# A change to a kernel

A Trainium2 kernel in raw Bass for eight cores. Each change is traced through the code before it is run; then its result is given, and at the end why.

## The inputs

From the reference program:

~~~python
D_MODEL = 2048
BATCH = 1
SEQ = 256
DEPTH = 1
D_MIX = D_MODEL
D_CONV = D_MIX // 2
CONV_GROUPS = 16
CONV_WIDTH = 3
D_MLSTM = D_MIX - D_CONV
MLSTM_HEADS = 4
MLSTM_HEAD_DIM = D_MLSTM // MLSTM_HEADS
MLSTM_CHUNK = 64
N_KEYS = 128
N_EXPERTS = N_KEYS * N_KEYS
PEER_HEADS = 8
PEER_TOPK = 16
D_KEY = 256
PEER_BLOCK = 128
EPS = 1e-6
D_IN_PROJ = 3 * D_CONV + 4 * D_MLSTM + 2 * MLSTM_HEADS
kernel_name = "hymba_conv_mlstm_peer_layer"
_drawn_inputs = setup_inputs
def setup_inputs(seed: int = 0) -> dict:
    key = jax.random.key(seed)
    ks = jax.random.split(key, 16)
    f32 = jnp.float32
    nrm = lambda k, shape, s: jax.random.normal(k, shape, f32) * s
    x = jax.random.normal(ks[0], (BATCH, SEQ, D_MODEL), f32)
    norm_mix_g = 1.0 + nrm(ks[1], (DEPTH, D_MODEL), 0.02)
    w_in = nrm(ks[2], (DEPTH, D_MODEL, D_IN_PROJ), D_MODEL ** -0.5)
    b_igate = nrm(ks[3], (DEPTH, MLSTM_HEADS), 0.1)
    b_fgate = jnp.linspace(3.0, 6.0, MLSTM_HEADS, dtype=f32)[None, :] + nrm(ks[4], (DEPTH, MLSTM_HEADS), 0.1)
    conv_w = nrm(ks[5], (DEPTH, CONV_WIDTH, D_CONV), CONV_WIDTH ** -0.5)
    mlstm_norm_g = 1.0 + nrm(ks[6], (DEPTH, D_MLSTM), 0.02)
    w_out = nrm(ks[7], (DEPTH, D_MIX, D_MODEL), D_MIX ** -0.5)
    norm_ffn_g = 1.0 + nrm(ks[8], (DEPTH, D_MODEL), 0.02)
    w_query = nrm(ks[9], (DEPTH, D_MODEL, PEER_HEADS * D_KEY), D_MODEL ** -0.5)
    sub_keys_1 = nrm(ks[10], (DEPTH, N_KEYS, D_KEY // 2), (D_KEY // 2) ** -0.5)
    sub_keys_2 = nrm(ks[11], (DEPTH, N_KEYS, D_KEY // 2), (D_KEY // 2) ** -0.5)
    expert_u = nrm(ks[12], (DEPTH, N_EXPERTS, D_MODEL), D_MODEL ** -0.5)
    expert_v = nrm(ks[13], (DEPTH, N_EXPERTS, D_MODEL), PEER_HEADS ** -0.5)
    norm_final_g = 1.0 + nrm(ks[14], (D_MODEL,), 0.02)
    return {"x": x, "norm_mix_g": norm_mix_g, "w_in": w_in, "b_igate": b_igate,
            "b_fgate": b_fgate, "conv_w": conv_w, "mlstm_norm_g": mlstm_norm_g,
            "w_out": w_out, "norm_ffn_g": norm_ffn_g, "w_query": w_query,
            "sub_keys_1": sub_keys_1, "sub_keys_2": sub_keys_2, "expert_u": expert_u,
            "expert_v": expert_v, "norm_final_g": norm_final_g}
def setup_inputs(seed=0):
    import zlib
    import numpy as np
    out = dict(_drawn_inputs(seed))
    spreads = {}
    factors = {'b_igate': 200.0, 'mlstm_norm_g': 11.384, 'norm_final_g': 21.516, 'norm_ffn_g': 11.915}
    for name, (base, spread) in spreads.items():
        noise = np.random.default_rng([zlib.crc32(name.encode()), seed]).standard_normal(out[name].shape)
        drawn = base * np.exp(spread * noise) if base else spread * noise
        out[name] = __import__('jax').numpy.asarray(drawn.astype(out[name].dtype))
    for name, factor in factors.items():
        out[name] = (out[name] * factor).astype(out[name].dtype)
    return out
~~~

## The kernel

This version passes the check below. Parts that the changes do not touch are left out, as marked.

~~~python
from contextlib import ExitStack
import concourse.bass as bass
from concourse import mybir
ALU = mybir.AluOpType
ACT = mybir.ActivationFunctionType
AX_X = mybir.AxisListType.X
F32 = mybir.dt.float32
U32 = mybir.dt.uint32
P = 128
CORES = 8
EPS = 1e-6
LOWEST = -3.4028234663852886e38
FAR = 1e30
EXP_FLOOR = -200.0
T, D = 256, 2048
OWN = T // CORES
C = D // P
UC = C // 2
NH, DH = 4, 256
DC, DM = 1024, 1024
NK, DK = 128, 128
PH, TOPK = 8, 16
HALF = TOPK // 2
BLOCK = D // 4
UW = 2048
MATRICES = (("q", 8), ("k", 8), ("cx", 8), ("cc", 8), ("v", 8), ("cb", 8), ("o", 8), ("out", 16),
            ("query0", 8), ("query1", 8))
FIRST = {}
WEIGHT_TILES = 0
for _name, _n in MATRICES:
    FIRST[_name] = WEIGHT_TILES
    WEIGHT_TILES += _n
SLOTS = 16
IN_FLIGHT = 5
SHARES = 4
NAMED_BANKS = (4, 7, 5, 6)
COUNT_BANK = 6
SPREAD_BANKS = (5, 7)
SMALL = {}
SMALL_W = 0
for _name, _n in (("g_mix", C), ("gate_w", C * 2 * NH), ("b_i", 1), ("b_f", 1), ("start", 1), ("causal", OWN),
                  ("same_token", P), ("taps", 3 * DC // P), ("g_ml", DM // P), ("keys", 2 * NK)):
    SMALL[_name] = slice(SMALL_W, SMALL_W + _n)
    SMALL_W += _n
def hybrid_layer(nc, x, small, gains, weights, expert_u, expert_v, out):
    with ExitStack() as ctx:
        def sb(name, shape, dt=F32):
            return ctx.enter_context(nc.sbuf_tensor(name, shape, dt))
        def sem(name):
            return ctx.enter_context(nc.semaphore(name))
        ring = sb("ring", [P, SLOTS, UW])
        x_nat = sb("x_nat", [P, 2, D])
        xnT = sb("xnT", [P, C, T])
        work = sb("work", [P, 2 * D])
        gate_w = work[:, :].rearrange("p (g k m) -> p g k m", g=2, m=P)
        G = work[:, 0:D]
        GT = work[:, D:2 * D].rearrange("p (k m) -> p k m", m=P)
        sxT = sb("sxT", [P, C, P])
        smalls = sb("smalls", [P, SMALL_W])
# ... lines 60 to 71 left out
        Z, E, LF, F_SUM, A, ONES, VALID = (rows[:, i, :] for i in range(7))
        SEEN_BIAS = rows[:, 3, :]
# ... lines 74 to 87 left out
        X_SQ, X_MS, X_ROOT, X_INV, X_TMP = (col(2 * i, 2) for i in range(5))
        M_MAX, F_OWN, M_T, LIMIT, NQ, DEN = (col(10 + i) for i in range(6))
        SQ, MS, ROOT, INV, TMP, WARM, EPS_COL, TOKEN_AHEAD = (col(16 + i) for i in range(8))
        area = x_nat[:, :, :].rearrange("p a d -> p (a d)")
        taken = [0]
        def after_window(words):
            taken[0] += words
            assert taken[0] <= 2 * D
            return area[:, taken[0] - words:taken[0]]
        pairs = lambda n: after_window(2 * n).rearrange("p (s n) -> p s n", s=2)
        scores, left = pairs(NK), pairs(T)
        cand = after_window(T)
        top_v, top_i, top_f = pairs(TOPK), pairs(TOPK).bitcast(U32), pairs(TOPK)
        best_v, best_i = after_window(TOPK), after_window(TOPK).bitcast(U32)
        half_i, half_f, found = pairs(TOPK).bitcast(U32), pairs(TOPK), pairs(TOPK)
        match = after_window(2 * TOPK * TOPK).rearrange("p (s k a) -> p s k a", s=2, a=TOPK)
        idx_f = pairs(TOPK)
        gate, dots, acts = pairs(TOPK), pairs(TOPK), pairs(TOPK)
        total = after_window(2)
        spread = after_window(2 * TOPK * OWN).rearrange("p (g k t) -> p g k t", g=2, t=OWN)
        idx, v_idx = sb("idx", [P, 2, TOPK], U32), sb("v_idx", [P, 2, TOPK], U32)
        unused, sharers, kept = after_window(TOPK), after_window(TOPK), after_window(TOPK)
        own_spot, count = after_window(TOPK), after_window(TOPK * OWN)
        beyond = pairs(TOPK)
        per_share = lambda: after_window(SHARES * TOPK).rearrange("p (r k) -> p r k", k=TOPK)
        four = lambda n: after_window(n * SHARES).rearrange("p (i r) -> p i r", r=SHARES)
        spot_i, spot_f, key, top_key = after_window(TOPK).bitcast(U32), after_window(TOPK), after_window(TOPK), after_window(HALF)
        share_key, share_i, share_acts, share = four(1), four(3).bitcast(U32), per_share(), four(1)
        alone, share_f, same_key = ([after_window(TOPK) for _ in range(3)], [four(3) for _ in range(3)],
                                    [per_share() for _ in range(3)])
        turned = sxT[:, :, :].rearrange("p k m -> p (k m)")
        named = (turned, work[:, D - TOPK:2 * D - TOPK])
        own_names, named_or_own = work[:, 2 * D - TOPK:2 * D], work[:, D - TOPK:2 * D]
        to_column = [t.rearrange("p (r n) -> p r n", r=SHARES) for t in (turned, work[:, D:2 * D], turned)]
        to_row = [rows[:, 2 * i:2 * i + 2, :].rearrange("p a t -> p (a t)").rearrange("p (r m) -> p r m", m=P)
                  for i in range(2)] + [mixT[:, :, :].rearrange("p c t -> p (c t)").rearrange("p (r m) -> p r m", m=P)]
        products = [xnT[:, i * UC:(i + 1) * UC, :].rearrange("p k t -> p (k t)") for i in range(2)]
        ps = ctx.enter_context(nc.psum_tensor("ps", [P, 8, 512], F32))
        flat = ps[:, :, :].rearrange("p b n -> p (b n)")
        chunks = flat.rearrange("p (k t) -> p k t", t=T)
        x_rep = flat[:, 0:D]
        gathered = [sem(f"gathered{s}") for s in range(SLOTS)]
        landed = [sem(f"landed{s}") for s in range(SLOTS)]
        x_landed = [sem(f"x_landed{a}") for a in range(2)]
        small_landed, gains_landed, out_stored = sem("small_landed"), sem("gains_landed"), sem("out_stored")
        rest_stored = sem("rest_stored")
        constants, own_taken, own_copied = sem("constants"), sem("own_taken"), sem("own_copied")
        gains_spread, gains_copied = sem("gains_spread"), sem("gains_copied")
        tile_used, dotted, summed = sem("tile_used"), sem("dotted"), sem("summed")
        dve_step, warm = sem("dve_step"), sem("warm")
        x_squared, x_mean, x_root, x_inv, xs_dve, xs_act = (
            sem("x_squared"), sem("x_mean"), sem("x_root"), sem("x_inv"), sem("xs_dve"), sem("xs_act"))
        x_turned, xnT_dve, xnT_act = sem("x_turned"), sem("xnT_dve"), sem("xnT_act")
        gate_w_ready, gates_done, gate_act, gate_dve = (
            sem("gate_w_ready"), sem("gates_done"), sem("gate_act"), sem("gate_dve"))
        q_copied, q_turned, qT_ready = sem("q_copied"), sem("q_turned"), sem("qT_ready")
        G_copied, G_turned, GT_ready, S_done, sw_ready, sw_turned, swT_ready = (
            sem("G_copied"), sem("G_turned"), sem("GT_ready"), sem("S_done"), sem("sw_ready"),
            sem("sw_turned"), sem("swT_ready"))
        sx_done, sxT_ready, h_ready, h_squared, h_mean, h_root = (
            sem("sx_done"), sem("sxT_ready"), sem("h_ready"), sem("h_squared"), sem("h_mean"),
            sem("h_root"))
        cx_copied, u_ready, u_turned, uT_ready = (
            sem("cx_copied"), sem("u_ready"), sem("u_turned"), sem("uT_ready"))
        cb_copied, cb_turned, conv_ready = (
            sem("cb_copied"), sem("cb_turned"), sem("conv_ready"))
        o_ready, ml_ready, ml_turned, mix_ready = (
            sem("o_ready"), sem("ml_ready"), sem("ml_turned"), sem("mix_ready"))
        x1_ready, squared, sum_done, root_done, xn2_ready, xn2_turned, xn2T_ready, rep_done = (
            sem("x1_ready"), sem("squared"), sem("sum_done"), sem("root_done"),
            sem("xn2_ready"), sem("xn2_turned"), sem("xn2T_ready"), sem("rep_done"))
        s_done, s_copied, soft_in, soft_out, idx_ready, acts_ready, v_idx_ready, spread_ready = (
            sem("s_done"), sem("s_copied"), sem("soft_in"), sem("soft_out"), sem("idx_ready"), sem("acts_ready"),
            sem("v_idx_ready"), sem("spread_ready"))
        idx_named, names_copied, shares_found, routes_ready, shares_ready, main_ready, mixed = (
            sem("idx_named"), sem("names_copied"), sem("shares_found"), sem("routes_ready"), sem("shares_ready"),
            sem("main_ready"), sem("mixed"))
        spots_known, counted, beyond_ready, apart_ready = (
            sem("spots_known"), sem("counted"), sem("beyond_ready"), sem("apart_ready"))
        y_sum_done, y_root_done, out_ready = (
            sem("y_sum_done"), sem("y_root_done"), sem("out_ready"))
        def slot(n):
            return n % SLOTS
        def wait_landed(eng, n):
            if n < WEIGHT_TILES:
                eng.wait_ge(landed[slot(n)], 16 * (n // SLOTS + 1))
            else:
                eng.wait_ge(gathered[slot(n)], 16 * ((n - WEIGHT_TILES) // SLOTS + 1))
        def u_tile(g, k):
            return WEIGHT_TILES + TOPK * g + k
        def v_tile(g, k):
            return u_tile(g, k) + 2 * TOPK
        def last_of(name):
            return FIRST[name] + dict(MATRICES)[name]
        def free_slot(eng, n):
            before = n - SLOTS
            if before < 0:
                return
            if before < WEIGHT_TILES:
                eng.wait_ge(tile_used, before + 1)
                return
            m = before - WEIGHT_TILES
            if m < 2 * TOPK:
                eng.wait_ge(dotted, m + 1)
            else:
                eng.wait_ge(summed, m - 2 * TOPK + 1)
        with nc.Block() as block:
            @block.sync
            def _(sp):
                for a in range(2):
                    sp.dma_start(x_nat[:, a, :], x[a * P:(a + 1) * P, :]).then_inc(x_landed[a], 16)
                for n in range(WEIGHT_TILES):
                    free_slot(sp, n)
                    sp.dma_start(ring[:, slot(n), :], weights[n]).then_inc(landed[slot(n)], 16)
                sp.wait_ge(out_ready, 1)
                sp.dma_start(out[:, 0:T], x1[:, 0:T]).then_inc(out_stored, 16)
                sp.wait_ge(out_stored, 16)
                sp.wait_ge(rest_stored, 16)
            @block.gpsimd
            def _(pool):
                pool.memset(ident, 0.0).then_inc(constants, 1)
                pool.iota(place[:, :], [[1, T]], base=0, channel_multiplier=0,
                          allow_small_or_imprecise_dtypes=True).then_inc(constants, 1)
                pool.wait_ge(constants, 2)
                pool.affine_select(out=ident, in_=ident, compare_op=ALU.not_equal, fill=1.0, base=0,
                                   pattern=[[-1, P]], channel_multiplier=1).then_inc(constants, 1)
                pool.wait_ge(small_landed, 16)
                for g in range(2):
                    src = part("gate_w").rearrange("p (k n) -> p k n", k=C)[:, :, g * NH:(g + 1) * NH]
                    nc.gpsimd.tensor_copy(gate_w[:, g, :, :].rearrange("p k (h t) -> p k h t", h=NH),
                                          src.unsqueeze(3).broadcast_to([P, C, NH, OWN])).then_inc(gate_w_ready, 1)
                pool.wait_ge(sx_done, 4)
                pool.iota(own_spot, [[P, TOPK]], base=P, channel_multiplier=1,
                          allow_small_or_imprecise_dtypes=True).then_inc(spots_known, 1)
                pool.iota(count, [[1, TOPK * OWN]], base=0, channel_multiplier=0,
                          allow_small_or_imprecise_dtypes=True).then_inc(spots_known, 1)
                for g in range(2):
                    for k in range(TOPK):
                        if k % HALF == 0:
                            pool.wait_ge(idx_ready, 2 * g + k // HALF + 1)
                        n = u_tile(g, k)
                        free_slot(pool, n)
                        if g == 0 and k >= IN_FLIGHT:
                            wait_landed(pool, u_tile(0, k - IN_FLIGHT))
                        pool.indirect_dma_start(
                            ring[:, slot(n), :], None, expert_u,
                            bass.IndirectOffsetOnAxis(ap=idx[:, g, k:k + 1], axis=0))\
                            .then_inc(gathered[slot(n)], 16)
                for g in range(2):
                    pool.wait_ge(v_idx_ready, g + 1)
                    for k in range(TOPK):
                        n = v_tile(g, k)
                        free_slot(pool, n)
                        pool.indirect_dma_start(
                            ring[:, slot(n), :], None, expert_v,
                            bass.IndirectOffsetOnAxis(ap=v_idx[:, g, k:k + 1], axis=0),
                            bounds_check=NK * NK - 1, oob_is_err=False).then_inc(gathered[slot(n)], 16)
            @block.tensor
            def _(pe):
                def weight_tile(n):
                    wait_landed(pe, n)
                    return ring[:, slot(n), :]
                def project(name, lhs, groups, bank):
                    rows_of, width = P // groups, 1024 // groups
                    for i in range(8):
                        w = weight_tile(FIRST[name] + i)
                        for kk in range(2):
                            k = 2 * i + kk
                            for g in range(groups):
                                last = nc.tensor.matmul(
                                    ps[g * rows_of:(g + 1) * rows_of, bank, 0:width], lhs(k, g),
                                    w[:, kk * 1024 + g * width:kk * 1024 + (g + 1) * width],
                                    start=k == 0, stop=k == C - 1)
                        last.then_inc(tile_used, 1)
                own = lambda k, g: xnT[:, k, T - OWN:T]
                own_and_before = lambda k, g: xnT[:, k, T - 64:T]
                pe.wait_ge(constants, 3)
                pe.wait_ge(x_landed[1], 16)
# ... lines 266 to 278 left out
                for g in range(2):
                    for k in range(C):
                        if g == 0 and k % 2 == 0:
                            pe.wait_ge((xnT_dve, xnT_act)[k // 2 % 2], k // 4 * 2 + 2)
                        last = nc.tensor.matmul(ps[:, 0, g * T:(g + 1) * T], gate_w[:, g, k, :], xnT[:, k, :],
                                                start=k == 0, stop=k == C - 1)
                    last.then_inc(gates_done, 1)
# ... lines 286 to 295 left out
                def turn_G(j):
                    pe.wait_ge(G_copied, j + 1)
                    if j >= 2:
                        pe.wait_ge(GT_ready, j - 1)
                    for c in range(4):
                        last = nc.tensor.transpose(ps[:, 2 + j % 2, c * P:(c + 1) * P],
                                                   G[:, j * BLOCK + c * P:j * BLOCK + (c + 1) * P], ident)
                    last.then_inc(G_turned, 1)
# ... lines 304 to 316 left out
                for k in range(C):
                    if k % 4 == 0:
                        pe.wait_ge(GT_ready, k // 4 + 1)
                    last = nc.tensor.matmul(ps[:, 1, 0:T], GT[:, k, :], xnT[:, k, :], start=k == 0, stop=k == C - 1)
                last.then_inc(S_done, 1)
                project("cx", own_and_before, 2, 2)
# ... lines 323 to 368 left out
                for b in range(4):
                    last = nc.tensor.matmul(ps[:, b, :], same_token[b * OWN:(b + 1) * OWN, :],
                                            xn2[b * OWN:(b + 1) * OWN, :], start=True, stop=True)
                last.then_inc(rep_done, 1)
                def name_quarter(g, i):
                    pe.wait_ge(idx_ready, 2 * g + i // 2 + 1)
                    if g == 1:
                        pe.wait_ge(names_copied, i + 1)
                    for k in range(4):
                        last = nc.tensor.matmul(ps[:, NAMED_BANKS[i], k * P:(k + 1) * P],
                                                idx_f[:, g, 4 * i + k:4 * i + k + 1].broadcast_to([P, P]), ident,
                                                start=True, stop=True)
                    last.then_inc(idx_named, 1)
# ... lines 382 to 400 left out
                def main_part(g, start, stop):
                    pe.wait_ge(main_ready, g + 1)
                    return nc.tensor.matmul(ps[:, SPREAD_BANKS[g], :], ident,
                                            spread[:, g, :, :].rearrange("p k t -> p (k t)"), start=start, stop=stop,
                                            skip_group_check=True)
                def shared_part(i, start, stop):
                    pe.wait_ge(shares_ready, i + 1)
                    for r in range(SHARES):
                        last = nc.tensor.matmul(ps[:, SPREAD_BANKS[(i + 1) // 2], :], to_row[i][:, r, :], to_column[i][:, r, :],
                                                start=start and r == 0, stop=stop and r == SHARES - 1,
                                                skip_group_check=True)
                    return last
                def count_sharers(i, start, stop):
                    pe.wait_ge(routes_ready, i + 1)
                    for r in range(SHARES):
                        last = nc.tensor.matmul(ps[:, COUNT_BANK, :], to_row[i][:, r, :], to_column[i][:, r, :],
                                                start=start and r == 0, stop=stop and r == SHARES - 1,
                                                skip_group_check=True)
                    last.then_inc(counted, 1)
# ... lines 420 to 427 left out
                for g in range(2):
                    pe.wait_ge(spread_ready, g + 1)
                    for k in range(TOPK):
                        if g == 0 and k == HALF:
                            shared_part(2, False, False)
                            main_part(1, False, True).then_inc(mixed, 1)
                        v = weight_tile(v_tile(g, k))
                        for b in range(4):
                            last = nc.tensor.matmul(ps[b * OWN:(b + 1) * OWN, 4, :], spread[:, g, k, :],
                                                    v[:, b * BLOCK:(b + 1) * BLOCK], start=False,
                                                    stop=g == 1 and k == TOPK - 1, skip_group_check=True)
                        last.then_inc(summed, 1)
                pe.wait_ge(squared, 2)
# ... lines 441 to 443 left out
            def _(act):
# ... lines 445 to 448 left out
                for a in range(2):
                    act.wait_ge(x_landed[a], 16)
                    nc.scalar.activation(xnT[:, a * UC:(a + 1) * UC, :].rearrange("p k t -> p (k t)"), x_nat[:, a, :], ACT.Square,
                                         accum_out=X_SQ[:, a:a + 1]).then_inc(x_squared, 1)
                act.wait_ge(x_mean, 1)
                nc.scalar.activation(X_ROOT, X_MS, ACT.Sqrt).then_inc(x_root, 1)
                act.wait_ge(x_inv, 1)
                act.wait_ge(own_taken, 1)
                nc.scalar.activation(x_nat[:, 1, :], x_nat[:, 1, :], ACT.Copy, scale=X_INV[:, 1:2]).then_inc(xs_act, 1)
                act.wait_ge(small_landed, 16)
                for k in range(C):
                    if k // 2 % 2 == 1:
                        act.wait_ge(x_turned, k // 2 + 1)
                        nc.scalar.activation(xnT[:, k, :], chunks[:, k, :], ACT.Copy, scale=g_mix[:, k:k + 1])\
                            .then_inc(xnT_act, 1)
                act.wait_ge(gate_dve, 1)
# ... lines 465 to 471 left out
                for i, g in enumerate((g_ffn, g_final)):
                    nc.scalar.activation(g[:, :], ps[:, 2 + i, :], ACT.Copy).then_inc(gains_copied, 1)
                act.wait_ge(tile_used, last_of("q"))
                nc.scalar.activation(q_sb[:, :], ps[:, 1, 0:T], ACT.Copy).then_inc(q_copied, 1)
                for j in range(4):
                    act.wait_ge(tile_used, FIRST["k"] + 2 * (j + 1))
                    nc.scalar.activation(G[:, j * BLOCK:(j + 1) * BLOCK], ps[:, 4 + j, :], ACT.Copy, scale=DH ** -0.5)\
                        .then_inc(G_copied, 1)
                act.wait_ge(sw_turned, 1)
                nc.scalar.activation(swT[:, :, :].rearrange("p a m -> p (a m)"), ps[:, 1, T:2 * T], ACT.Copy)\
                    .then_inc(swT_ready, 1)
                act.wait_ge(tile_used, last_of("cx"))
                nc.scalar.activation(u_nat, ps[:, 2, :], ACT.Copy).then_inc(cx_copied, 1)
                act.wait_ge(u_turned, 1)
                nc.scalar.activation(uT[:, :, :].rearrange("p (b c) t -> p c b t", b=2),
                                     ps[:, 2, :].rearrange("p (c b t) -> p c b t", c=4, b=2), ACT.Copy)\
                    .then_inc(uT_ready, 1)
                act.wait_ge(h_ready, 1)
                nc.scalar.activation(q_sb[:, :], h_sb, ACT.Square, accum_out=SQ).then_inc(h_squared, 1)
                act.wait_ge(h_mean, 1)
                nc.scalar.activation(ROOT, MS, ACT.Sqrt).then_inc(h_root, 1)
                act.wait_ge(tile_used, last_of("cb"))
                nc.scalar.activation(cb_sb, ps[:, 1, 0:T], ACT.Copy).then_inc(cb_copied, 1)
                act.wait_ge(tile_used, last_of("o"))
                nc.scalar.activation(sig_o, ps[:, 3, 0:DH], ACT.Sigmoid).then_inc(o_ready, 1)
                act.wait_ge(o_ready, 1)
                nc.scalar.activation(WARM, WARM, ACT.Sqrt)
                act.wait_ge(x1_ready, 1)
                nc.scalar.activation(xn2, x1, ACT.Square, accum_out=SQ).then_inc(squared, 1)
                act.wait_ge(sum_done, 1)
                nc.scalar.activation(ROOT, ps[:, 5, 0:1], ACT.Sqrt, scale=1.0 / D, bias=EPS_COL).then_inc(root_done, 1)
                def copy_names(g):
                    for i in range(4):
                        act.wait_ge(idx_named, 4 * g + i + 1)
                        nc.scalar.activation(named[g][:, i * BLOCK:(i + 1) * BLOCK], ps[:, NAMED_BANKS[i], :], ACT.Copy)\
                            .then_inc(names_copied, 1)
                def routes(i):
                    act.wait_ge(shares_found, (1, 3, 3)[i])
                    act.wait_ge(spots_known, 2)
                    for r in range(SHARES):
                        nc.scalar.activation(to_row[i][:, r, :], place[:, 0:P], ACT.Abs,
                                             bias=share_f[i][:, 1, r:r + 1]).then_inc(apart_ready, 1)
                        nc.scalar.activation(to_column[i][:, r, :], count, ACT.Abs,
                                             bias=share_f[i][:, 2, r:r + 1]).then_inc(apart_ready, 1)
                    act.wait_ge(apart_ready, 2 * SHARES * (i + 1))
                    nc.scalar.activation(to_row[i], to_row[i], ACT.Relu, scale=-1.0, bias=ONES[:, 0:1])
                    nc.scalar.activation(to_column[i], to_column[i], ACT.Relu, scale=-1.0, bias=ONES[:, 0:1])\
                        .then_inc(routes_ready, 1)
                for g in range(2):
                    act.wait_ge(tile_used, last_of(f"query{g}"))
                    nc.scalar.activation(q_sb[:, :], ps[:, 4 + g, 0:T], ACT.Copy).then_inc(q_copied, 1)
                    act.wait_ge(s_done, g + 1)
                    nc.scalar.activation(scores[:, :, :].rearrange("p s n -> p (s n)"), ps[:, 7 - g, 0:2 * NK], ACT.Copy)\
                        .then_inc(s_copied, 1)
                    if g == 1:
                        copy_names(0)
                    act.wait_ge(soft_in, g + 1)
                    nc.scalar.activation(gate[:, g, :], gate[:, g, :], ACT.Exp).then_inc(soft_out, 1)
                copy_names(1)
                routes(0)
                routes(1)
                for g in range(2):
                    act.wait_ge(dotted, TOPK * (g + 1))
                    nc.scalar.activation(acts[:, g, :], dots[:, g, :], ACT.Gelu).then_inc(acts_ready, 1)
                    act.wait_ge(mixed, g + 1)
                    nc.scalar.activation(spread[:, g, :, :].rearrange("p k t -> p (k t)"), ps[:, SPREAD_BANKS[g], :], ACT.Copy)\
                        .then_inc(spread_ready, 1)
                    if g == 0:
                        routes(2)
                nc.scalar.activation(WARM, WARM, ACT.Sqrt)
                act.wait_ge(summed, 2 * TOPK)
                nc.scalar.activation(xn2, ps[:, 4, :], ACT.Square, accum_out=SQ).then_inc(squared, 1)
                act.wait_ge(y_sum_done, 1)
                nc.scalar.activation(ROOT, ps[:, 5, 0:1], ACT.Sqrt, scale=1.0 / D, bias=EPS_COL).then_inc(y_root_done, 1)
                act.wait_ge(out_ready, 2)
                act.dma_start(out[:, T:], x1[:, T:]).then_inc(rest_stored, 16)
            @block.vector
            def _(dve):
                steps = [0]
                def chain(ins):
                    steps[0] += 1
                    ins.then_inc(dve_step, 1)
                    dve.wait_ge(dve_step, steps[0])
                def inverse_root(ms, root, inv, tmp):
                    chain(nc.vector.reciprocal(inv, root))
                    chain(nc.vector.scalar_tensor_tensor(out=tmp, in0=inv, scalar=-0.5, in1=inv, op0=ALU.mult, op1=ALU.mult))
                    chain(nc.vector.tensor_tensor(tmp, tmp, ms, ALU.mult))
                    chain(nc.vector.scalar_tensor_tensor(out=inv, in0=tmp, scalar=1.5, in1=inv, op0=ALU.add, op1=ALU.mult))
# ... lines 560 to 572 left out
                for k in range(C):
                    if k // 2 % 2 == 0:
                        dve.wait_ge(x_turned, k // 2 + 1)
                        nc.vector.tensor_scalar(xnT[:, k, :], chunks[:, k, :], g_mix[:, k:k + 1], None, ALU.mult)\
                            .then_inc(xnT_dve, 1)
                dve.wait_ge(constants, 2)
# ... lines 579 to 623 left out
                def tap(w, dst):
                    return nc.vector.tensor_tensor(dst, uT[:, :, 30 + w:30 + w + OWN],
                                                   taps[:, w, :].unsqueeze(2).broadcast_to([P, 8, OWN]), ALU.mult)
                dve.wait_ge(uT_ready, 1)
# ... lines 628 to 650 left out
                def inverse_root_of_mean(summed_up, rooted):
                    dve.wait_ge(summed_up, 2)
                    chain(nc.vector.tensor_scalar(MS, ps[:, 7, 0:1], 1.0 / D, EPS, ALU.mult, ALU.add))
                    dve.wait_ge(rooted, 1)
                    chain(nc.vector.reciprocal(INV, ROOT))
                    chain(nc.vector.scalar_tensor_tensor(out=TMP, in0=INV, scalar=MS, in1=INV, op0=ALU.mult, op1=ALU.mult))
                    chain(nc.vector.tensor_scalar(TMP, TMP, -0.5, 1.5, ALU.mult, ALU.add))
# ... lines 658 to 666 left out
                def top8(groups):
                    for src, values, places, _ in groups:
                        last = nc.vector.max(values[:, 0:HALF], src)
                    chain(last)
                    for src, values, places, _ in groups:
                        last = nc.vector.max_index(places[:, 0:HALF], values[:, 0:HALF], src)
                    return last
                def next8(groups):
                    for src, values, _, spare in groups:
                        last = nc.vector.match_replace(spare, values[:, 0:HALF], src, LOWEST)
                    chain(last)
                    for _, values, _, spare in groups:
                        last = nc.vector.max(values[:, HALF:], spare)
                    chain(last)
                    for _, values, places, spare in groups:
                        last = nc.vector.max_index(places[:, HALF:], values[:, HALF:], spare)
                    return last
                def experts_of(g, i):
                    ks = slice(i * HALF, (i + 1) * HALF)
# ... lines 686 to 697 left out
                def query_turned(g):
                    dve.wait_ge(q_turned, g + 2)
                    nc.vector.tensor_copy(qT[:, :, :].rearrange("p c m -> p (c m)"), ps[:, 4 + g, T:2 * T])\
                        .then_inc(qT_ready, 1)
                def choose(g):
                    dve.wait_ge(s_copied, g + 1)
                    by_key = [(scores[:, s, :], top_v[:, s, :], top_i[:, s, :], left[:, s, 0:NK]) for s in range(2)]
                    chain(top8(by_key))
                    chain(next8(by_key))
                    chain(nc.vector.tensor_tensor(cand.rearrange("p (a b) -> p a b", b=TOPK),
                                                  top_v[:, 0, :].unsqueeze(2).broadcast_to([P, TOPK, TOPK]),
                                                  top_v[:, 1, :].unsqueeze(1).broadcast_to([P, TOPK, TOPK]), ALU.add))
                    nc.vector.tensor_copy(top_f, top_i)
                    by_pair = [(cand, best_v, best_i, left[:, 0, :])]
                    chain(top8(by_pair))
                    experts_of(g, 0)
                    chain(next8(by_pair))
                    experts_of(g, 1)
                    nc.vector.tensor_scalar(gate[:, g, :], best_v[:, :], best_v[:, 0:1], None, ALU.subtract)\
                        .then_inc(soft_in, 1)
                    dve.wait_ge(soft_out, g + 1)
                    chain(nc.vector.tensor_reduce(total[:, g:g + 1], gate[:, g, :], AX_X, ALU.add))
                    chain(nc.vector.reciprocal(total[:, g:g + 1], total[:, g:g + 1]))
                    chain(nc.vector.tensor_scalar(gate[:, g, :], gate[:, g, :], total[:, g:g + 1], None, ALU.mult))
                def dot(g, k):
                    n = u_tile(g, k)
                    done = TOPK * g + k
                    if done >= 2:
                        dve.wait_ge(dotted, done - 1)
                    wait_landed(dve, n)
                    u = ring[:, slot(n), :]
                    nc.vector.scalar_tensor_tensor(out=products[k % 2], in0=u, scalar=1.0, in1=x_rep, op0=ALU.mult, op1=ALU.mult,
                                                   accum_out=dots[:, g, k:k + 1]).then_inc(dotted, 1)
                def find_shares(i):
                    dve.wait_ge(names_copied, (4, 8, 8)[i])
                    table = (named[0], named_or_own, named[1])[i]
                    for half in (slice(0, HALF), slice(HALF, TOPK)):
                        last = nc.vector.max_index(spot_i[:, half], idx_f[:, i // 2, half], table)
                    chain(last)
                    chain(nc.vector.tensor_scalar(spot_f, spot_i, float(P), None, ALU.add))
                    if i != 1:
                        dve.wait_ge(spots_known, 1)
                        chain(nc.vector.tensor_tensor(key, spot_f, own_spot, ALU.not_equal))
                        chain(nc.vector.tensor_tensor(key, key, spot_f, ALU.mult))
                    else:
                        chain(nc.vector.scalar_tensor_tensor(out=key, in0=spot_f, scalar=float(P + TOPK * P),
                                                             in1=spot_f, op0=ALU.is_lt, op1=ALU.mult))
                        chain(nc.vector.tensor_tensor(key, key, alone[0], ALU.mult))
                    chain(nc.vector.max(top_key, key))
                    chain(nc.vector.tensor_scalar(share_key[:, 0, :], top_key[:, 0:SHARES], 0.5, None, ALU.max))
                    nc.vector.tensor_scalar(alone[i], key, share_key[:, 0, SHARES - 1:SHARES], None, ALU.is_lt)
                    nc.vector.tensor_tensor(same_key[i], key.unsqueeze(1).broadcast_to([P, SHARES, TOPK]),
                                            share_key[:, 0, :].unsqueeze(2).broadcast_to([P, SHARES, TOPK]), ALU.is_equal)
                    chain(nc.vector.tensor_copy(share_i[:, 2, :], share_key[:, 0, :]))
                    nc.vector.tensor_scalar(share_i[:, 0, :], share_i[:, 2, :], 7, None, ALU.logical_shift_right)
                    chain(nc.vector.tensor_scalar(share_i[:, 1, :], share_i[:, 2, :], P - 1, None, ALU.bitwise_and))
                    chain(nc.vector.tensor_scalar(share_f[i][:, 0:2, :], share_i[:, 0:2, :], -1.0, None, ALU.mult))
                    nc.vector.tensor_scalar(share_f[i][:, 2, :], share_f[i][:, 0, :], float(OWN), TOKEN_AHEAD, ALU.mult, ALU.subtract)\
                        .then_inc(shares_found, 1)
                def give_shares(i):
                    chain(nc.vector.tensor_tensor(share_acts, same_key[i],
                                                  acts[:, i // 2, :].unsqueeze(1).broadcast_to([P, SHARES, TOPK]), ALU.mult))
                    chain(nc.vector.tensor_reduce(share[:, 0, :], share_acts, AX_X, ALU.add))
                    dve.wait_ge(counted, i + 1)
                    nc.vector.tensor_tensor(to_row[i], to_row[i], share[:, 0, :].unsqueeze(2).broadcast_to([P, SHARES, P]),
                                            ALU.mult).then_inc(shares_ready, 1)
                def look_beyond(g):
                    dve.wait_ge(counted, (1, 3)[g])
                    chain(nc.vector.tensor_reduce(sharers, ps[:, COUNT_BANK, :].rearrange("p (k t) -> p k t", t=OWN), AX_X, ALU.max))
                    nc.vector.tensor_scalar(beyond[:, g, :], sharers, 0.0, float(NK * NK), ALU.is_equal, ALU.mult)\
                        .then_inc(beyond_ready, 1)
                def weigh(g):
                    lists = ((0, 1), (2,))[g]
                    dve.wait_ge(acts_ready, g + 1)
                    chain(nc.vector.tensor_tensor(acts[:, g, :], acts[:, g, :], gate[:, g, :], ALU.mult))
                    of = acts[:, g, :]
                    for i in lists:
                        chain(nc.vector.tensor_tensor(kept, of, alone[i], ALU.mult))
                        of = kept
                    chain(nc.vector.scalar_tensor_tensor(out=unused, in0=kept, scalar=0.0, in1=beyond[:, g, :],
                                                         op0=ALU.is_equal, op1=ALU.mult))
                    nc.vector.tensor_tensor(v_idx[:, g, :], unused, idx[:, g, :], ALU.add).then_inc(v_idx_ready, 1)
                    nc.vector.tensor_tensor(spread[:, g, :, :], kept.unsqueeze(2).broadcast_to([P, TOPK, OWN]),
                                            same_token[:, 0:OWN].unsqueeze(1).broadcast_to([P, TOPK, OWN]), ALU.mult)\
                        .then_inc(main_ready, 1)
                    for i in lists:
                        give_shares(i)
                query_turned(0)
                choose(0)
                nc.vector.tensor_copy(own_names, idx_f[:, 0, :])
                chain(nc.vector.scalar_tensor_tensor(out=cand[:, 0:OWN], in0=place[:, 0:OWN], scalar=-float(OWN),
                                                     in1=same_token[:, 0:OWN], op0=ALU.add, op1=ALU.mult))
                chain(nc.vector.tensor_reduce(TOKEN_AHEAD, cand[:, 0:OWN], AX_X, ALU.add))
                dve.wait_ge(rep_done, 1)
                for k in range(3):
                    dot(0, k)
                query_turned(1)
                choose(1)
                find_shares(0)
                for k in range(3, 6):
                    dot(0, k)
                find_shares(1)
                for k in range(6, 9):
                    dot(0, k)
                find_shares(2)
                for k in range(9, 12):
                    dot(0, k)
                look_beyond(0)
                for k in range(12, TOPK):
                    dot(0, k)
                dot(1, 0)
                weigh(0)
                for k in range(1, 12):
                    dot(1, k)
                look_beyond(1)
                for k in range(12, TOPK):
                    dot(1, k)
# ... lines 815 to 820 left out
def build_program():
    nc = bass.Bass("TRN2", target_bir_lowering=False)
    dram = lambda name, shape, kind="ExternalInput": nc.dram_tensor(name, shape, F32, kind=kind).ap()
    hybrid_layer(nc, dram("x_window", (T, D)), dram("small", (P, SMALL_W)), dram("gains", (4, 2 * BLOCK + P)),
                 dram("weights", (WEIGHT_TILES, P, UW)), dram("expert_u", (NK * NK, D)), dram("expert_v", (NK * NK, D)),
                 dram("out", (P, BLOCK), "ExternalOutput"))
    return nc
def kernel(x, norm_mix_g, w_in, b_igate, b_fgate, conv_w, mlstm_norm_g, w_out, norm_ffn_g, w_query, sub_keys_1,
           sub_keys_2, expert_u, expert_v, norm_final_g):
# ... lines 830 to 833 left out
    def two_chunks(w):
        return w.reshape(8, 2, P, 1024).transpose(0, 2, 1, 3).reshape(8, P, UW)
    cols = lambda c0: w_in[:, c0:c0 + 1024]
    k_T = cols(3 * DC + DM).T.reshape(NH, 2, P, 4, BLOCK).transpose(3, 1, 2, 0, 4).reshape(8, P, UW)
# ... lines 838 to 865 left out
    r = run_bass_kernel_spmd(build_program(), in_maps, core_ids=list(range(CORES)))
    return np.concatenate([r.results[c]["out"].reshape(4, OWN, BLOCK).transpose(1, 0, 2).reshape(OWN, D)
                           for c in range(CORES)])[None]
~~~

## The check

Each version is built for the chip and then run in the instruction-level simulator with its race detector on. The run must end, and the outputs must be finite and agree with the reference within bounds. A version can fail by a data race, a semaphore race, a deadlock, NaN or inf, wrong values, a read of memory that it has not written, or a refusal by the build. The simulator fills memory that was never written with NaN and refuses most reads of bytes that still belong to an earlier tile. The race detector takes semaphore waits and drains, with what follows from them, as order. Queue order serves between TensorE's matmuls and transposes, except in the row-tile case below; on another engine it does not order a compute instruction's write after an earlier compute instruction's read, whatever the distance. It also counts as data races, when nothing orders them, two engines on one PSUM bank and 32-partition quadrant, reads included; two matmuls from different row tiles of one tiling mode into one bank and quadrant; and two Pool instructions in which different Q7 cores both read or both write the same 16 partitions, the cores being counted from each operand's start partition. A wait on an engine's compute instruction covers its earlier compute instructions. Most reads of SBUF or PSUM bytes last written under another tensor's name are refused, padding included.

## Change 1, to the kernel above

~~~diff
--- before.py
+++ after.py
@@ -33,6 +33,7 @@
 SLOTS = 16
 IN_FLIGHT = 5
 SHARES = 4
+BY_POOL = (5, 8, 11, 14)
 NAMED_BANKS = (4, 7, 5, 6)
 COUNT_BANK = 6
 SPREAD_BANKS = (5, 7)
@@ -121,7 +122,7 @@
         to_column = [t.rearrange("p (r n) -> p r n", r=SHARES) for t in (turned, work[:, D:2 * D], turned)]
         to_row = [rows[:, 2 * i:2 * i + 2, :].rearrange("p a t -> p (a t)").rearrange("p (r m) -> p r m", m=P)
                   for i in range(2)] + [mixT[:, :, :].rearrange("p c t -> p (c t)").rearrange("p (r m) -> p r m", m=P)]
-        products = [xnT[:, i * UC:(i + 1) * UC, :].rearrange("p k t -> p (k t)") for i in range(2)]
+        x_spread_sb = xnT[:, 0:UC, :].rearrange("p k t -> p (k t)")
         ps = ctx.enter_context(nc.psum_tensor("ps", [P, 8, 512], F32))
         flat = ps[:, :, :].rearrange("p b n -> p (b n)")
         chunks = flat.rearrange("p (k t) -> p k t", t=T)
@@ -132,6 +133,7 @@
         small_landed, gains_landed, out_stored = sem("small_landed"), sem("gains_landed"), sem("out_stored")
         rest_stored = sem("rest_stored")
         constants, own_taken, own_copied = sem("constants"), sem("own_taken"), sem("own_copied")
+        x_spread, multiplied, summed_by_act = sem("x_spread"), sem("multiplied"), sem("summed_by_act")
         gains_spread, gains_copied = sem("gains_spread"), sem("gains_copied")
         tile_used, dotted, summed = sem("tile_used"), sem("dotted"), sem("summed")
         dve_step, warm = sem("dve_step"), sem("warm")
@@ -179,6 +181,8 @@
             return u_tile(g, k) + 2 * TOPK
         def last_of(name):
             return FIRST[name] + dict(MATRICES)[name]
+        def dve_dots(m):
+            return m - sum(1 for k in BY_POOL if k < m)
         def free_slot(eng, n):
             before = n - SLOTS
             if before < 0:
@@ -187,8 +191,10 @@
                 eng.wait_ge(tile_used, before + 1)
                 return
             m = before - WEIGHT_TILES
-            if m < 2 * TOPK:
-                eng.wait_ge(dotted, m + 1)
+            if m in BY_POOL:
+                eng.wait_ge(summed_by_act, BY_POOL.index(m) + 1)
+            elif m < 2 * TOPK:
+                eng.wait_ge(dotted, dve_dots(m + 1))
             else:
                 eng.wait_ge(summed, m - 2 * TOPK + 1)
         with nc.Block() as block:
@@ -221,11 +227,18 @@
                           allow_small_or_imprecise_dtypes=True).then_inc(spots_known, 1)
                 pool.iota(count, [[1, TOPK * OWN]], base=0, channel_multiplier=0,
                           allow_small_or_imprecise_dtypes=True).then_inc(spots_known, 1)
+                def multiply(k):
+                    pool.wait_ge(x_spread, 1)
+                    wait_landed(pool, u_tile(0, k))
+                    u = ring[:, slot(u_tile(0, k)), :]
+                    nc.gpsimd.tensor_tensor(u, u, x_spread_sb, ALU.mult).then_inc(multiplied, 1)
                 for g in range(2):
                     for k in range(TOPK):
                         if k % HALF == 0:
                             pool.wait_ge(idx_ready, 2 * g + k // HALF + 1)
                         n = u_tile(g, k)
+                        if g == 1 and k in BY_POOL:
+                            multiply(k)
                         free_slot(pool, n)
                         if g == 0 and k >= IN_FLIGHT:
                             wait_landed(pool, u_tile(0, k - IN_FLIGHT))
@@ -517,6 +530,11 @@
                     nc.scalar.activation(to_row[i], to_row[i], ACT.Relu, scale=-1.0, bias=ONES[:, 0:1])
                     nc.scalar.activation(to_column[i], to_column[i], ACT.Relu, scale=-1.0, bias=ONES[:, 0:1])\
                         .then_inc(routes_ready, 1)
+                def sum_product(i):
+                    act.wait_ge(multiplied, i + 1)
+                    u = ring[:, slot(u_tile(0, BY_POOL[i])), :]
+                    nc.scalar.activation(u, u, ACT.Copy, accum_out=dots[:, 0, BY_POOL[i]:BY_POOL[i] + 1])\
+                        .then_inc(summed_by_act, 1)
                 for g in range(2):
                     act.wait_ge(tile_used, last_of(f"query{g}"))
                     nc.scalar.activation(q_sb[:, :], ps[:, 4 + g, 0:T], ACT.Copy).then_inc(q_copied, 1)
@@ -527,11 +545,19 @@
                         copy_names(0)
                     act.wait_ge(soft_in, g + 1)
                     nc.scalar.activation(gate[:, g, :], gate[:, g, :], ACT.Exp).then_inc(soft_out, 1)
+                    if g == 0:
+                        act.wait_ge(rep_done, 1)
+                        nc.scalar.activation(x_spread_sb, x_rep, ACT.Copy).then_inc(x_spread, 1)
                 copy_names(1)
                 routes(0)
+                sum_product(0)
+                sum_product(1)
                 routes(1)
+                sum_product(2)
+                sum_product(3)
+                act.wait_ge(summed_by_act, len(BY_POOL))
                 for g in range(2):
-                    act.wait_ge(dotted, TOPK * (g + 1))
+                    act.wait_ge(dotted, dve_dots(TOPK * (g + 1)))
                     nc.scalar.activation(acts[:, g, :], dots[:, g, :], ACT.Gelu).then_inc(acts_ready, 1)
                     act.wait_ge(mixed, g + 1)
                     nc.scalar.activation(spread[:, g, :, :].rearrange("p k t -> p (k t)"), ps[:, SPREAD_BANKS[g], :], ACT.Copy)\
@@ -720,13 +746,12 @@
                     chain(nc.vector.reciprocal(total[:, g:g + 1], total[:, g:g + 1]))
                     chain(nc.vector.tensor_scalar(gate[:, g, :], gate[:, g, :], total[:, g:g + 1], None, ALU.mult))
                 def dot(g, k):
+                    if g == 0 and k in BY_POOL:
+                        return
                     n = u_tile(g, k)
-                    done = TOPK * g + k
-                    if done >= 2:
-                        dve.wait_ge(dotted, done - 1)
                     wait_landed(dve, n)
                     u = ring[:, slot(n), :]
-                    nc.vector.scalar_tensor_tensor(out=products[k % 2], in0=u, scalar=1.0, in1=x_rep, op0=ALU.mult, op1=ALU.mult,
+                    nc.vector.scalar_tensor_tensor(out=u, in0=u, scalar=1.0, in1=x_rep, op0=ALU.mult, op1=ALU.mult,
                                                    accum_out=dots[:, g, k:k + 1]).then_inc(dotted, 1)
                 def find_shares(i):
                     dve.wait_ge(names_copied, (4, 8, 8)[i])
~~~

### Trace

1. The diff, hunk by hunk.
 - `BY_POOL = (5, 8, 11, 14)` names four products of the first list.
 - `products` (both halves of `xnT`) goes; `x_spread_sb` is `xnT[:, 0:UC, :]`, 8 * 256 = 2048 words.
 - New semaphores: `x_spread`, `multiplied`, `summed_by_act`.
 - `dve_dots(m)` counts the products below m that VectorE still makes; `free_slot` uses it, or `summed_by_act` for a BY_POOL tile.
 - Pool gains `multiply(k)`, in place in a ring slot, called in the g = 1 gather loop.
 - ScalarE gains `sum_product(i)`, in place with `accum_out` into `dots`, plus a copy of `x_rep` into `x_spread_sb` after the first Exp.
 - ScalarE's Gelu wait becomes `dve_dots(TOPK * (g + 1))`, after a wait for all of `summed_by_act`.
 - `dot` skips BY_POOL, loses its `dotted` wait and writes over `u`.

2. Counts. `dve_dots(16)` = 12 and `dve_dots(32)` = 28. VectorE makes 12 products for g = 0 and 16 for g = 1, so `dotted` ends at 28. For m = 6, `dve_dots(7)` = 6, and products 0 to 4 and 6 are six. For m = 31 the wait is 28, the last value. In `free_slot`, m = 5 waits for `summed_by_act` 1 and m = 14 for 4. These agree.

3. Do the in-place ring writes meet other users of a slot? `WEIGHT_TILES` is 88, so u_tile(0, 5) = 93 is slot 13, and u_tile(1, 5) = 109 is slot 13 again. Pool multiplies after `wait_landed`, ScalarE reads after `multiplied` 1, and the next gather waits for `summed_by_act` 1. VectorE's `dot(0, 0)` writes slot 8 after its landing, and u_tile(1, 0) waits for `dotted` 1. The v tile that follows u_tile(1, 5), with m = 21, waits for `dve_dots(22)` = 18, which counts products 16 to 21 after the first 12. Each slot has its closing wait.

4. Does the removed `dotted` wait leave two products on one buffer? It protected the two alternating `products` buffers. Each product now has its own ring slot and its own `dots` column, so neighbouring products share no destination. The wait has nothing left to protect.

5. Can the new waits form a cycle? Pool's g = 1 loop at k = 5 needs `x_spread` 1 and slots 0 to 4 free, hence `dotted` 5. VectorE reaches products 3 and 4 after `find_shares(0)`, which needs `names_copied` 4, given by ScalarE before the g = 1 Exp. ScalarE then runs `routes(0)` and stops in `sum_product(0)` for Pool. At k = 8 Pool needs `dotted` 7 for slot 7; VectorE has run products 6 and 7 after `find_shares(1)`, which needs `names_copied` 8 from `copy_names(1)`, before `routes(0)`. `routes(1)` needs `shares_found` 3, from `find_shares(2)`, which precedes product 9. `look_beyond(0)` waits for `counted` 1, which follows `routes(0)`. At k = 14 Pool needs products 12 and 13, made after `look_beyond(0)`. `weigh(0)` waits for Gelu, which waits for `summed_by_act` 4 and `dotted` 12. No printed edge runs backwards; the left-out PE lines hold the place of `count_sharers(0)`.

6. Are the operands legal? Pool's `tensor_tensor` has both inputs and its output in SBUF, [128, 2048] each, so the ban on GpSimd in PSUM is not touched. ScalarE reads 2048 fp32 of PSUM, under the 4K free limit that the Trainium skill's ScalarE page gives. `u` and `x_spread_sb` start at partition 0.

7. Who else uses `xnT[:, 0:UC, :]` when ScalarE writes it? The earlier matmuls on `xnT` printed here come before `rep_done` on TensorE's queue, and ScalarE waits for `rep_done` 1. VectorE's earlier work is covered by `soft_in` 1. Where `xn2T` lives is in left-out lines; the old `products[0]` was written in the same place after the same `rep_done`. Pool reads the copy after `x_spread` 1. Nothing printed shows a clash in SBUF.

8. Who else reads `x_rep` when ScalarE copies it? `x_rep = flat[:, 0:D]` covers 2048 words of `ps`, banks 0 to 3, on all four quadrants. ScalarE's new lines are `act.wait_ge(rep_done, 1)` and `nc.scalar.activation(x_spread_sb, x_rep, ACT.Copy).then_inc(x_spread, 1)`, straight after the Exp that raises `soft_out` to 1.
 VectorE passes `dve.wait_ge(soft_out, 1)` inside `choose(0)`, does three chained steps on `total` and `gate`, copies `own_names`, does two chained steps for `TOKEN_AHEAD`, waits for `rep_done` 1, and calls `dot(0, 0)`, whose `in1=x_rep` reads the same four banks.

9. Is there a wait that puts those two reads in order? Forward, from ScalarE to VectorE: `x_spread` is awaited only in Pool's `multiply`. `dot(0, 0)` waits for `rep_done` 1 and `gathered[8]` 16. That gather needs `idx_ready` 1, raised in `experts_of` (left out; called before `soft_in`), and `tile_used` 73, since 88 - 16 = 72. Tile 72 is the first of query0, and ScalarE's earlier wait `last_of("query0")` = 80 shows that it was used before the copy. Gathers for g = 0 make no call to `multiply`. So `dot(0, 0)` can start without the copy having ended.
 Backward, from VectorE to ScalarE: the copy waits for `soft_in` 1, `rep_done` 1 and nothing about `dotted`. So the copy can start without the product having ended. ScalarE's next wait is for query1, after the copy. Nothing orders the pair for `dot(0, 1)` and `dot(0, 2)` either, with slots 9 and 10.

10. Does it matter that both only read? The Trainium skill's PSUM page states that two engines on one bank and 32-partition quadrant collide, ScalarE read with VectorE read included, and that colliding readers mostly get wrong data. The check counts reads too. The failure stands on every schedule, since the detector goes by order and no order exists.

11. Weighing. Slots, counts, operand legality and waits close. The unordered reads of banks 0 to 3, by ScalarE's `x_spread_sb` copy and VectorE's first products, are found and not closed by any printed line. Both sides are fully printed, and the left-out lines do not sit between them. The forecast is a PSUM bank conflict reported as a data race.

Verdict before the run: it fails with a data race (chance of passing: 4 in 100).

### Result

The version failed with a data race.

~~~text
PsumBankConflict: PSUM bank conflict (core 0): DVE READ(ps) and the earlier Activation READ(ps) both use PSUM bank 0, partitions 0-31, and nothing orders them: the earlier instruction is Activation instruction #40 and engine DVE is only synchronized with Activation instructions through #39.
Prior Instruction I-1647 : ACT Activation out=[dt.float32@xnT_set:[[4096, 128], [1, 2048]]] in=[dt.float32@ps_set:[[4096, 128], [1, 2048]], 0, 1, 0] func=ActivationFunctionType.Copy  update:S[x_spread]++1
Current Instruction I-1966 : DVE TensorScalarPtr out=[dt.float32@ring_set+16384:[[32768, 128], [1, 2048]], dt.float32@x_nat_set+1824:[[4096, 128], [1, 1]]] in=[dt.float32@ring_set+16384:[[32768, 128], [1, 2048]], 1, dt.float32@ps_set:[[4096, 128], [1, 2048]]] op0=AluOpType.mult reverse0=False op1=AluOpType.mult reverse1=False apply_transpose=False is_tensor_scalar_addr=False is_scalar_tensor_tensor=True is_tensor_tensor_scan=False negate_second_output=False  update:S[dotted]++1
~~~

## Trying a fix

Step 9 found this fault. `Activation` I-1647 is the copy that raises `x_spread`; `DVE` I-1966 is `dot(0, 0)`, writing ring word 16384, slot 8. Both read `ps` from bank 0. VectorE needs the copy's completion before its first product.

~~~diff
--- before.py
+++ after.py
@@ -815,4 +815,5 @@
                 chain(nc.vector.tensor_reduce(TOKEN_AHEAD, cand[:, 0:OWN], AX_X, ALU.add))
                 dve.wait_ge(rep_done, 1)
+                dve.wait_ge(x_spread, 1)
                 for k in range(3):
                     dot(0, k)
~~~

Every VectorE read of `x_rep` follows the new wait, so all four banks are ordered after the copy. The copy needs only `soft_in` 1 and `rep_done` 1; `choose(0)` has already raised the former, and the message shows that the copy was issued, so no cycle arises there. The count of 1 is final. The risk is a fault hidden in the later Pool and ScalarE handover or in left-out TensorE lines, but its slots and counts close. Chance of passing: 90 in 100.

The patched version passed the check.

The pass confirms the added order and shows no second fault in the simulator; the patched version was not run on a chip. The patch cures the fault and gives up only the overlap of the copy with VectorE's first products, which the bank rule forbids. The kept `dve.wait_ge(rep_done, 1)` is now redundant, since the copy itself waits for `rep_done`. The printed lines show no other place to mend.

## Why change 1 failed

Two engines may not access one PSUM bank and 32-partition quadrant without order, even when both only read. The check says so; of the chip, the Trainium skill's PSUM page states that such accesses collide when they happen at the same time. Before the change no ScalarE copy of `x_rep` stood beside VectorE's products, so `rep_done` was enough. That page measures such reads, when they overlap, raising `PSUM_COLLISION` and returning wrong data; whether these would overlap on a chip is open.

The trace in hindsight. The forecast was right and the cause is the reported one. Step 9 decided it, by looking for an order in both directions. Steps 2, 3 and 8 recount correctly where the finding uses them.

Step 5 misnumbers ring slots: what it calls slots 0 to 4 and slot 7 are the slots of products 0 to 4 and 7, which `slot` places at 8 to 12 and 15. Its counts, `dotted` 5 and 7, and its conclusion stand.

Step 5 rested partly on left-out TensorE lines for `count_sharers(0)`, and step 7 on the unseen place of `xn2T`. The pass of the patched version settles both for the simulator, since it keeps the whole change. Step 9 also leaned on `experts_of`, without needing it for the finding.

To carry over. When a change makes an engine read or write a PSUM bank and 32-partition quadrant that another engine also reads or writes, look for waits that order the two accesses with each other, in either direction and directly or through other engines; a shared wait on the producer alone does not.
